# A change to a kernel

A Trainium2 kernel in raw Bass. Each change is traced through the code before it is run; then its result is given, and at the end why.

## The inputs

From the reference program:

~~~python
D_MODEL = 1024
BATCH = 1
SEQ = 256
DEPTH = 2
N_MIXERS = 2
N_SSM_LAYERS = (DEPTH + 1) // 2
N_ATT_LAYERS = DEPTH // 2
SSM_WIDTH = D_MODEL // 2
SSM_CH = 16
SSM_GROUPS = SSM_WIDTH // SSM_CH
SSM_STATE = 64
DT_MIN, DT_MAX = 1e-3, 1e-1
HEAD_DIM = 64
N_HEADS = D_MODEL // HEAD_DIM
N_KV_HEADS = N_HEADS // 4
KV_GROUP = N_HEADS // N_KV_HEADS
IDX_HEADS = max(4, D_MODEL // 128)
IDX_DIM = 64
TOPK_MAX = 256
Q_BLOCK = 128
ROPE_THETA = 10000.0
ATT_SPLITS = (N_HEADS * HEAD_DIM, N_KV_HEADS * HEAD_DIM, N_KV_HEADS * HEAD_DIM,
              IDX_HEADS * IDX_DIM, IDX_DIM, IDX_HEADS)
ATT_IN_COLS = sum(ATT_SPLITS)
D_FF = 4 * D_MODEL
NORM_EPS = 1e-6
DEPTH_2 = 1
SSD_EXPAND = 2
D_INNER = SSD_EXPAND * D_MODEL
SSD_HEAD_DIM = 64
SSD_HEADS = D_INNER // SSD_HEAD_DIM
SSD_GROUPS = 8
D_STATE = 128
SSD_CONV = 4
SSD_CHUNK = 128
SSD_CONV_DIM = D_INNER + 2 * SSD_GROUPS * D_STATE
SSD_NORM_GROUP = D_INNER // SSD_GROUPS
ATTN_WINDOWS = (128, 512, 2048)
ATTN_BLOCK = 128
def setup_inputs(seed=0):
    out = dict(first_inputs(seed))
    for name, value in second_inputs(seed + 1).items():
        if name != "x":
            out[name + "_2"] = value
    return out
def setup_inputs(seed=0):
    import zlib
    import numpy as np
    out = dict(_drawn_inputs(seed))
    spreads = {}
    factors = {'ssm_lam_re': 49.958,
     'norm1_g_2': 2.832,
     'ssd_conv_b_2': 8.0,
     'd_skip_2': 21.654,
     'ssd_norm_g_2': 4.318,
     'q_norm_g_2': 8.0,
     'k_norm_g_2': 8.0,
     'norm2_g_2': 3.214,
     'ffn_conv_b_2': 8.0}
    for name, (base, spread) in spreads.items():
        noise = np.random.default_rng([zlib.crc32(name.encode()), seed]).standard_normal(out[name].shape)
        drawn = base * np.exp(spread * noise) if base else spread * noise
        out[name] = __import__('jax').numpy.asarray(drawn.astype(out[name].dtype))
    for name, factor in factors.items():
        out[name] = (out[name] * factor).astype(out[name].dtype)
    return out
~~~

## The kernel

This version passes the check below. Parts that the changes do not touch are left out, as marked.

~~~python
import concourse.bass as bass
from concourse import mybir
from contextlib import ExitStack
import numpy as np
F32 = mybir.dt.float32
F32R = mybir.dt.float32r
BF16 = mybir.dt.bfloat16
I32 = mybir.dt.int32
ALU = mybir.AluOpType
ACT = mybir.ActivationFunctionType
AXIS = mybir.AxisListType
P = 128
# ... lines 13 to 55 left out
P_ATT, P_B2, P_SSD, P_WOUT2 = 37, 82, 111, 143
class Ring:
    def __init__(self):
        self.n, self.uses, self.off = 0, [0] * 4, 0
    def next(self):
        s, k, n = self.n % 4, self.uses[self.n % 4] + self.off, self.n + self.off * 4
        self.n += 1
        self.uses[s] += 1
        return s, k, n
# ... lines 65 to 83 left out
def build(nc, ins, out):
    ctx = ExitStack()
    with ctx:
# ... lines 87 to 89 left out
        def S(name):
            if name not in sems:
                sems[name] = ctx.enter_context(nc.semaphore(name))
            return sems[name]
# ... lines 94 to 118 left out
        rstd = sb("rstd", [P, 2])
        arena = sb("arena", [P, 19456])
        acc = ctx.enter_context(nc.psum_tensor("acc", [P, TB, D], F32))
        wk = ctx.enter_context(nc.psum_tensor("wk", [P, 4, 512], F32))
        accf = acc[:, :, :].rearrange("p a n -> p (a n)")
        def carve(at, *shape):
            n = int(np.prod(shape))
            v = arena[:, at:at + n]
            if len(shape) == 2:
                return v.rearrange("p (a b) -> p a b", a=shape[0])
            if len(shape) == 3:
                return v.rearrange("p (a b c) -> p a b c", a=shape[0], b=shape[1])
            return v
        ident = cst[:, C_ID:C_ID + P]
        cosT = cst[:, C_COS:C_COS + 128].rearrange("p (b d) -> p b d", b=TB)
        sinT = cst[:, C_SIN:C_SIN + 128].rearrange("p (b d) -> p b d", b=TB)
        dilm = cst[:, C_DIL:C_DIL + 768].rearrange("p (g n) -> p g n", g=3)
        def pcol(block, r):
            return cols[:, block, r:r + 1]
        def halves(t, tb, n):
            return t[:, tb, n * 512:(n + 1) * 512]
        wt5 = carve(0, ST, 2, P)
        cq5 = carve(4096, 2, ST, CL * 32)
        ct5 = carve(8192, 2, ST, 32)
        w5 = carve(9216, 2, ST, CL * 32)
        e5 = carve(13312, ST, 3, NC)
        sm5 = carve(16384, 24, 16)
        brow = carve(0, 2, 2048)
        craw = carve(17280, 2, 4, 64)
        cpad = carve(17792, 2, 4, P)
        rows = carve(18816, 5, P)
        lp = carve(0, 4, 2, 512)
        m5 = carve(9216, ST, P)
        zf = carve(11264, 4, SEQ)
        z2f = carve(12288, 4, SEQ)
        btmp = [carve(13312 + n * 1024, ST, CL * 16) for n in range(3)] + [
            y[:, 1, :].rearrange("p (i n) -> p i n", i=ST)]
        gt5 = carve(14336, 4, SEQ)
        dd5 = carve(16768, ST, 32)[0:32]
        cc5 = carve(17280, 2, ST, 16)
        ctmp = [carve(17792, ST, CL * 16), btmp[3]]
        z5 = carve(18816, 512)
        u5 = y[:, 0, :].rearrange("p (i c) -> p i c", i=ST)
        mag4 = gpost[:, :].rearrange("p (i c) -> p i c", i=ST)
        bps = accf[:, 1536:2048].rearrange("p (r c i) -> p r i c", r=2, c=CH)
        pw5 = sb("pw5", [P, 2, 5, 16])
        gw5 = sb("gw5", [P, 2, 4, 16])
        drow = sb("drow", [16, 32])
        dcol = sb("dcol", [32, 16])
        pair = sb("pair", [1, 64])
        pairb = sb("pairb", [P, 32])
        alog = sb("alog", [P, SH])
        dtb = sb("dtb", [P, SH])
        squared = carve(13312, 2, 512)
        relu_b = carve(0, 2, 512)
        sq_b = carve(1024, 2, 512)
        v1 = carve(0, TB, KW)
        p1 = carve(512, 3, 512)
        pT1 = carve(2048, 2, 512)
        qT1 = carve(4240, 8, SEQ)
        kT1 = carve(6288, 4, SEQ)
        qiT = carve(7312, 4, SEQ)
        kiT = carve(8336, SEQ)
# ... lines 182 to 188 stand in the diff
        qk2 = carve(0, TB, AW)
        v2 = carve(3072, TB, AW)
        qT2 = carve(6144, 12, SEQ)
        kT2 = carve(9216, 12, SEQ)
        p2 = carve(0, 3, 768)
        pT2 = [carve(2304, 768), gpost[:, 0:768]]
        sqh = y[:, :, :].rearrange("p b n -> p (b n)").rearrange("p (u m) -> p u m", u=2)
        g_ssd = carve(12288, TB, D)
        dt_tok = carve(14336, TB, SH)
        a_tok = carve(14400, TB, SH)
        sp1 = carve(14464, TB, SH)
        sp2 = carve(14528, TB, SH)
        sp3 = carve(14592, TB, SH)
        hv2 = carve(14656, 16)
        ht2 = carve(14680, 16)
        hr2 = carve(14704, 16)
        zc = carve(0, 2, 2, SEQ)
        zt = carve(1024, 2, 2, SEQ)
        xpad = carve(2048, 2, 260)
        xconv = carve(2568, 2, SEQ)
        xtanh = carve(3080, 2, SEQ)
        xsc = carve(3592, 2, 2, SEQ)
        bcpad = carve(4616, 2, 260)
        bconv = carve(5136, 2, SEQ)
        btanh = carve(5648, 2, SEQ)
        bcc = carve(6160, 2, 2, SEQ)
        Lm = carve(7184, 4, 384)
        Xt = carve(8720, TB, SEQ)
        cbs = carve(9232, 384)
        yz = carve(9616, 2, 2, SEQ)
        sq2 = carve(10640, 2, SEQ)
        gv_ = carve(11152, SEQ)
        gt_ = carve(11408, SEQ)
        gr_ = carve(11664, SEQ)
        yn = carve(14900, 2, SEQ)
        fconv = carve(1040, 2, 2, SEQ)
        ftanh = carve(2064, 2, SEQ)
        fhid = carve(2576, 2, SEQ)
        wkf = wk[:, :, :].rearrange("p b n -> p (b n)")
        yf = y[:, :, :].rearrange("p b n -> p (b n)")
        small = sb("small", [P, 2, 4, 4])
        top8 = sb("top8", [P, 8])
        wi_s = sb("wi_s", [P, TB, IH])
        block = ctx.enter_context(nc.Block())
        def kview(w):
            return w.rearrange("(k p) n -> p k n", p=P)
        w1 = [kview(ins["mlp_w1"][l]) for l in range(2)]
        w2 = [kview(ins["mlp_w2"][l]) for l in range(2)]
        sw_in, sw_glu, sw_out = (kview(ins[n][0]) for n in ("ssm_w_in", "ssm_w_glu", "ssm_w_out"))
        aw_in, aw_out = kview(ins["att_w_in"][0]), kview(ins["att_w_out"][0])
        w_in2, w_ssd, w_atp, w_out2, w_up, w_dn = (
            kview(ins[n][0]) for n in ("w_in_2", "w_ssd_proj_2", "w_attn_proj_2", "w_out_2", "w_up_2", "w_down_2"))
        @block.sync
        def _(sp):
            ring = Ring()
            def load(a, b, shape):
                first = ring.n < 2
                s, _, piece = ring.next()
                rows_k, n = shape
                for part, src in zip("ab", (a, b)):
                    if not first:
                        sp.wait_ge(S(f"lo_{part}"), piece - 1)
                    dst = raw[:, s % 2, "ab".index(part), 0:rows_k * n]
# ... lines 252 to 347 left out
        SMALL = {P_ATT + 2: 8 * ATT_TAIL, P_B2 + 2: 8 * SH}
# ... lines 349 to 353 left out
        def low_part(eng, tensor_tensor, ring, part, n):
            s, _, piece = ring.next()
            m = n // 2
            cs = slice(0, m) if part == "a" else slice(m, n)
            eng.wait_ge(S(f"hi_{part}"), piece + 1)
            tensor_tensor(LO[:, s, cs], raw[:, s % 2, "ab".index(part), 0:m], HI[:, s, cs].bitcast(F32),
                          ALU.subtract).then_inc(S(f"lo_{part}"), 1)
        def rotate(eng, link, work, x, heads, tb, outs):
            r1, r2 = (work[:, u, 0:heads * HD].rearrange("p (a d) -> p a d", d=HD) for u in range(2))
            eng.tensor_tensor(r1, x, cosT[:, tb, :].unsqueeze(1).to_broadcast([P, heads, HD]), ALU.mult)
            eng.tensor_tensor(r2[:, :, 0:32], x[:, :, 32:64], sinT[:, tb, 0:32].unsqueeze(1).to_broadcast([P, heads, 32]),
                              ALU.mult)
            link(eng.tensor_tensor(r2[:, :, 32:64], x[:, :, 0:32],
                                   sinT[:, tb, 32:64].unsqueeze(1).to_broadcast([P, heads, 32]), ALU.mult))
            for o in outs:
                last = eng.tensor_tensor(o, r1, r2, ALU.add)
            return last
        def heads_of(t, c0, heads):
            return t[:, c0:c0 + heads * HD].rearrange("p (a d) -> p a d", d=HD)
        def o1_bank(n):
            return accf[:, 1024 + (n % 2) * 512:1536 + (n % 2) * 512] if n < 6 else wk[:, n % 2, :]
        def doubled(tb, c0, heads):
            v = roped[:, tb, c0:c0 + heads * 2 * HD].rearrange("p (a u d) -> p a u d", u=2, d=HD)
            return [v[:, :, u, :] for u in range(2)]
        @block.gpsimd
        def _(pool):
            ring = Ring()
            steps = Steps(pool, S("pool_step"))
            G = nc.gpsimd
            nc.gpsimd.memset(ones[:, :], 1.0)
            steps.link(G.memset(half[:, :], -0.5))
            def row_rstd(e):
                for tb in range(TB):
                    cs = slice(tb, tb + 1)
                    pool.wait_ge(S("ssq_ready"), 2 * (TB * e + tb) + 2)
                    steps.link(G.tensor_scalar(nv[:, cs], ssq[:, tb, 0:1], ssq[:, tb, 1:2], EPS, ALU.add, ALU.add))
                    G.tensor_tensor(rstd[:, cs], nv[:, cs], half[:, cs], ALU.pow).then_inc(S("rstd_ready"), 1)
            def upto(n):
                while ring.n <= n:
                    low_part(pool, nc.gpsimd.tensor_tensor, ring, "b", size(ring.n))
            def loop(turns, per, first):
                with pool.Fori(0, turns) as i:
                    ring.enter(i, per)
                    for j in range(4 * per):
                        low_part(pool, nc.gpsimd.tensor_tensor, ring, "b", size(first + j))
                ring.leave(turns)
            G.memset(w5[:, :, :, :], 0.0)
            G.memset(cq5[:, :, :, :], 0.0).then_inc(S("zero5_ready"), 1)
            row_rstd(0)
            pool.wait_ge(S("mag5_ready"), 1)
            G.memset(mag4[:, :, 0:1], 0.0)
            G.tensor_copy(mag4[:, :, 1:NC], sm5[:, 10, :].unsqueeze(2).to_broadcast([P, ST, NC - 1]))\
                .then_inc(S("mag4_ready"), 1)
            upto(0)
            pool.wait_ge(S("kk_psum"), 1)
            for k in range(3):
                G.memset(m5[32 * k:32 * k + 32, :, 0:32 * (3 - k)], 0.0).then_inc(S("m5_zero"), 1)
                pool.wait_ge(S("m5_zero"), k + 1)
            while ring.n <= 4:
                ring.next()
            pool.wait_ge(S("lo_b"), 5)
            upto(6)
            row_rstd(1)
            row_rstd(2)
            upto(8)
            upto(5)
            loop(7, 1, 9)
# ... lines 421 to 426 stand in the diff
            upto(P_ATT + 16)
            loop(7, 1, P_ATT + 17)
            upto(P_B2 + 1)
            row_rstd(7)
            row_rstd(8)
            upto(P_SSD + 5)
            while ring.n <= P_WOUT2:
                ring.next()
            pool.wait_ge(S("lo_b"), P_WOUT2 + 1)
            upto(P_WOUT2 + 5)
            row_rstd(9)
            upto(P_WOUT2 + 8)
            loop(9, 1, P_WOUT2 + 9)
            upto(P_WOUT2 + 4 + 43)
        def bank2(c):
            return 2 * ((c + (c > 0)) % 2)
        def last2(c):
            return P_B2 + 2 * c + 1 + (c > 0)
        @block.tensor
        def _(pe):
            ring = Ring()
            mm = nc.tensor.matmul
            def arrived():
                s, _, piece = ring.next()
                pe.wait_ge(S("lo_a"), piece + 1)
                pe.wait_ge(S("lo_b"), piece + 1)
                return s
            def used(ins):
                ins.then_inc(S("piece_done"), 1)
            def three(o, lh, ll, rh, rl, start, stop, skip=False):
                mm(o, lh, rh, start=start, stop=False, skip_group_check=skip)
                mm(o, lh, rl, start=False, stop=False, skip_group_check=skip)
                return mm(o, ll, rh, start=False, stop=stop, skip_group_check=skip)
            def ch_major(s, bank, paired=False, norm=None):
                for j in range(2):
                    for k in range(KD):
                        w = (j * KD + k) * P if paired else k * 256 + j * P
                        if norm is not None and j == 0:
                            xT_wait(norm, 1, k)
                        last = three(wk[:, bank, j * SEQ:(j + 1) * SEQ], HI[:, s, w:w + P], LO[:, s, w:w + P],
                                     XH[:, k, :], XL[:, k, :], k == 0, k == KD - 1)
                return last
            def tok_major(s, outs, k0, kt, n, start, stop, norm=None, first=None):
                for tb in range(TB):
                    for k in range(kt):
                        ts = slice(tb * P, (tb + 1) * P)
                        if norm is not None:
                            xT_wait(norm, tb, k0 + k)
                        if n < P and k % 4 == 0:
                            keep_busy(accf[:, 1536:2048], 1)
                        last = three(outs(tb), XH[:, k0 + k, ts], XL[:, k0 + k, ts], HI[:, s, k * n:(k + 1) * n],
                                     LO[:, s, k * n:(k + 1) * n], start and k == 0, stop and k == kt - 1)
                    if tb == 0 and first:
                        last.then_inc(S(first), 1)
                return last
            def keep_busy(o, n):
                for _ in range(n):
                    mm(o, zero_bf[:, 0:P], zero_bf[:, :], start=True, stop=True, skip_group_check=True)
            def clear_acc():
                for q in range(4):
                    mm(accf[:, q * 512:(q + 1) * 512], zero_bf[:, 0:P], zero_bf[:, :], start=True, stop=False,
                       skip_group_check=True)
            def down(s, tiles, last_group, kt=2, first=False, norm=None):
# ... lines 490 to 684 left out
            def index(job):
                tb, h0, nh = IJOBS[job]
                if job >= 2:
                    pe.wait_ge(S("rel_read"), job - 1)
                K = P * (tb + 1)
                for b in range(nh):
                    hd = h0 + 2 * b
                    hs = slice(64 * (hd % 2), 64 * (hd % 2) + 64)
                    o = 1024 + (job % 2) * 512 + b * K
                    last = mm(accf[:, o:o + K], qiT[hs, hd // 2, tb * P:(tb + 1) * P], kiT[hs, 0:K], start=True, stop=True)
# ... lines 695 to 731 left out
            def scores1(n):
                tb, h0, nh = JOBS1[n]
                K = P * (tb + 1)
# ... lines 735 to 739 left out
                for b in range(nh):
                    hd = h0 + 2 * b
                    hs = slice(64 * (hd % 2), 64 * (hd % 2) + 64)
                    o = wk[:, 2 + n % 2, b * K:(b + 1) * K]
                    last = mm(o, qT1[hs, hd // 2, tb * P:(tb + 1) * P], kT1[hs, hd // 4, 0:K], start=True, stop=True)
# ... lines 745 to 767 left out
            N1 = len(JOBS1)
# ... lines 769 to 783 left out
            for n in range(N1 + 1):
                if n + 2 < N1:
                    scores1(n + 2)
                if n < N1:
                    transposed1(n)
                if n >= N1 - 1:
                    if n == N1 - 1:
                        pe.wait_ge(S("o1_lo"), N1 // 2)
                    out_slots.append(arrived())
                    out_half(out_slots[-1], n - N1 + 1, 1)
# ... lines 794 to 799 left out
            pe.wait_ge(S("o1_lo"), N1)
# ... lines 801 to 857 left out
            def scores2(n):
                hd, tb = JOBS2[n]
                K = P * (tb + 1)
# ... lines 861 to 863 left out
                for gi in range(3):
                    o = (n % 2) * 1024 + gi * K
                    last = mm(wkf[:, o:o + K], qT2[hs, gi * 4 + hd // 2, tb * P:(tb + 1) * P],
                              kT2[hs, gi * 4 + hd // 2, 0:K], start=True, stop=True)
# ... lines 868 to 1048 left out
        def _(act):
# ... lines 1050 to 1061 left out
            def hi_next():
                m = size(ring.n) // 2
                s, k, n = ring.next()
# ... lines 1065 to 1069 left out
            def hi_to(n):
                while ring.n <= n:
                    hi_next()
# ... lines 1073 to 1115 left out
            hi_to(0)
            xT_high(0)
            hi_to(1)
# ... lines 1119 to 1173 left out
            hi_to(3)
            act.wait_ge(S("late_in"), 16 * N_LATE)
            A(alog[:, :], alog[:, :], ACT.Exp).then_inc(S("alog_ready"), 1)
            for b in range(2):
                act.wait_ge(S("x5_used"), 2 * b + 2)
                act.wait_ge(S("x5_ready"), 2 * b + 2)
                yc = accf[:, 512 * b:512 * b + 512].rearrange("p (q j c) -> p q j c", q=2, j=4)
                for j in range(4):
                    for o in range(CL):
                        last = A(zf[32 * j:32 * j + 32, 2 * b:2 * b + 2, o * NC:(o + 1) * NC], yc[32 * o:32 * o + 32, :, j, :],
                                 ACT.Gelu_apprx_tanh)
                steps.link(last)
                A(XH[:, 2 * b:2 * b + 2, :], zf[:, 2 * b:2 * b + 2, :], ACT.Copy).then_inc(S("z_hi"), 1)
            hi_to(4)
            load_gpost(0)
            act.wait_ge(S("glu_psum"), 1)
            for b in range(2):
                if b == 1:
                    done(2)
                A(gt5[:, 2 * b:2 * b + 2, :], wk[:, b, :].rearrange("p (j t) -> p j t", j=2), ACT.Tanh, scale=0.5)\
                    .then_inc(S("gt5_ready"), 1)
            for b in range(2):
                act.wait_ge(S("z2_ready"), b + 1)
                A(XH[:, 4 + 2 * b:6 + 2 * b, :].rearrange("p q (c t) -> p q c t", t=CL),
                  z2f[:, 2 * b:2 * b + 2, :].rearrange("p q (t c) -> p q c t", t=CL), ACT.Copy, scale=0.5)\
                    .then_inc(S("z2_hi"), 1)
            hi_to(6)
            post(1, 4)
            def mlp(layer, first):
                pre(2 * layer)
                xT_high(1 + 2 * layer)
                base = layer * MC
                def hidden(c, par, piece):
                    done(piece)
                    if not (isinstance(c, int) and c + base < 2):
                        act.wait_ge(S("hid_lo"), c + base - 1)
                    A(relu_b[:, par, :], wk[:, par, :], ACT.Relu).then_inc(S("hid_read"), 1)
                    act.wait_ge(S("hid_read"), c + base + 1)
                    A(HH[:, par, :, :], relu_b[:, par, :].rearrange("p (j t) -> p j t", j=2), ACT.Square)\
                        .then_inc(S("hid_hi"), 1)
                hi_to(first + 3)
                hidden(0, 0, first)
                def turn(c, piece):
                    hi_next()
                    hidden(c + 1, 1, piece)
                    hi_next()
                    hi_next()
                    hidden(c + 2, 0, piece + 2)
                    hi_next()
                turn(0, first + 1)
                with act.Fori(0, MC // 2 - 2) as i:
                    ring.enter(i, 1)
                    turn(i * 2 + 2, i * 4 + (first + 5))
                ring.leave(MC // 2 - 2)
                hi_to(first + 2 * MC)
                hidden(MC - 1, 1, first + 2 * MC - 3)
                hi_to(first + 2 * MC + 1)
                post(2 + 2 * layer, first + 2 * MC - 1)
            mlp(0, 5)
            pre(1)
            xT_high(2)
            def tile_evac(n, dst):
                act.wait_ge(S("qkT_psum"), n + 1)
                b, t = dst.shape[1], dst.shape[2]
                A(dst, accf[:, (n % 2) * 512:(n % 2) * 512 + b * t].rearrange("p (b t) -> p b t", b=b), ACT.Copy)\
# ... lines 1239 to 1247 stand in the diff
            tile_evac(1, qiT[:, :, P:SEQ])
            tile_evac(2, kiT[:, :].rearrange("p (b t) -> p b t", b=TB))
            hi_to(P_ATT + 7)
            act.wait_ge(S("k_roped"), 2)
            A(v1[:, :, :], wk[:, 0:2, KW:2 * KW], ACT.Copy).then_inc(S("v_read"), 1)
            index_relu(0)
            index_relu(1)
# ... lines 1255 to 1261 stand in the diff
            tile_evac(4, kT1[:, :, P:SEQ])
            hi_to(P_ATT + 10)
            tile_evac(5, qT1[:, 0:4, 0:P])
            tile_evac(6, qT1[:, 0:4, P:SEQ])
            hi_to(P_ATT + 11)
            def late_queries():
                act.wait_ge(S("q1T_psum"), 1)
                for tb in range(TB):
                    last = A(qT1[:, 4:8, tb * P:(tb + 1) * P], wk[:, tb, :].rearrange("p (b t) -> p b t", b=4), ACT.Copy)
                last.then_inc(S("q1T_read"), 1)
            def exps1(n):
                tb, h0, nh = JOBS1[n]
                K = P * (tb + 1)
                act.wait_ge(S("m1_ready"), n + 1)
                for b in range(nh):
                    ks = slice(b * K, (b + 1) * K)
                    last = A(p1[:, n % 3, ks], p1[:, n % 3, ks], ACT.Exp, bias=small[:, n % 2, 1, b:b + 1], scale=HD ** -0.5,
                             accum_out=small[:, n % 2, 2, b:b + 1])
                last.then_inc(S("e1_ready"), 1)
            def copies1(n):
                act.wait_ge(S("pT1_psum"), n + 1)
                A(pT1[:, n % 2, :], accf[:, (n % 2) * 512:(n % 2 + 1) * 512], ACT.Copy).then_inc(S("pT1_ready"), 1)
            def o1_high(n):
                tb, h0, nh = JOBS1[n]
                act.wait_ge(S("o1_psum"), n + 1)
                o = o1_bank(n)
                hs = slice(64 * (h0 % 2), 64 * (h0 % 2) + 64)
                A((OH if h0 < 8 else XH)[hs, h0 // 2:h0 // 2 + nh, tb * P:(tb + 1) * P],
                  o[hs, 0:nh * P].rearrange("p (a t) -> p a t", t=P), ACT.Copy).then_inc(S("o1_hi"), 1)
            N1 = len(JOBS1)
            exps1(0)
            exps1(1)
            for n in range(N1 + 1):
                if n < N1:
# ... lines 1296 to 1302 stand in the diff
                if n + 2 < N1:
                    exps1(n + 2)
            o1_high(N1 - 1)
            hi_to(P_ATT + 14)
            post(3, P_ATT + 12)
            mlp(1, P_ATT + 13)
            pre(3)
            xT_high(4)
            def qk_evac(c):
                gcol = pcol(2, R_QG if c < 3 else R_KG)
                dst, t = (qT2 if c < 3 else kT2), c % 3
                for tb in range(TB):
                    n = TB * (c if c < 3 else c - 3) + tb
                    act.wait_ge(S("qkT2_psum"), n + 1)
                    A(dst[:, 4 * t:4 * t + 4, tb * P:(tb + 1) * P],
                      accf[:, (n % 2) * 512:(n % 2 + 1) * 512].rearrange("p (b t) -> p b t", b=4), ACT.Copy,
                      scale=gcol).then_inc(S("qkT2_read"), 1)
            for c in range(9):
                hi_to(last2(c) + 3)
                done(last2(c))
                if 3 <= c < 6:
                    for tb in range(TB):
                        last = A(v2[:, tb, (c - 3) * 512:(c - 2) * 512], wk[:, bank2(c) + tb, :], ACT.Copy)
                    last.then_inc(S("v2_read"), 1)
                else:
                    j = c if c < 3 else c - 3
                    if j >= 2:
                        act.wait_ge(S("qk2_normed"), j - 1)
                    A(sqh[:, j % 2, :], wk[:, bank2(c):bank2(c) + 2, :].rearrange("p b n -> p (b n)"), ACT.Square)\
                        .then_inc(S("qk2_sq"), 1)
                if c == 0:
                    hi_to(last2(1) + 2)
                    act.wait_ge(S("sp_arg"), 1)
                    A(sp2[:, :, :], sp2[:, :, :], ACT.Exp).then_inc(S("sp_exp"), 1)
                elif not 3 <= c - 1 < 6:
                    qk_evac(c - 1)
            act.wait_ge(S("cs_psum"), 1)
            for n in range(3):
                last = A(gpall[:, :, G_NB + 4 * n:G_NB + 4 * n + 4],
                         accf[:, 1024 + n * 32:1024 + (n + 1) * 32].rearrange("p (g m) -> p g m", g=SG),
                         ACT.Copy, scale=(-1.0 if n < 2 else 1.0))
            last.then_inc(S("cs_read"), 1)
            hi_to(P_B2 + 22)
            def exps2(n):
                hd, tb = JOBS2[n]
                act.wait_ge(S("m2_ready"), n + 1)
                s = p2[:, n % 3, 0:3 * P * (tb + 1)]
                A(s, s, ACT.Exp, bias=small[:, n % 2, 1, 0:1], scale=HD ** -0.5,
                  accum_out=small[:, n % 2, 2, 0:1]).then_inc(S("e2_ready"), 1)
            def copies2(n):
                hd, tb = JOBS2[n]
                w = 3 * P * (tb + 1)
                act.wait_ge(S("pT2_psum"), n + 1)
                A(pT2[n % 2][:, 0:w], accf[:, 0:w], ACT.Copy).then_inc(S("pT2_ready"), 1)
            def o2_high(j):
                hd, tb = JOBS2[2 * j + 1]
                act.wait_ge(S("o2_psum"), j + 1)
                A(OH[:, hd // 2, tb * P:(tb + 1) * P], accf[:, 1024:1024 + P], ACT.Copy).then_inc(S("o2_hi"), 1)
            def gate_evac(c):
                done(P_B2 + 19 + c)
                dst = g_ssd if c < 4 else y
                A(dst[:, :, (c % 4) * 256:(c % 4 + 1) * 256],
                  accf[:, 1536:2048].rearrange("p (b n) -> p b n", b=TB), ACT.Tanh, scale=0.5)\
                    .then_inc(S("gate_read"), 1)
# ... lines 1367 to 1371 left out
            for n in range(N2 + 1):
# ... lines 1373 to 1378 left out
                if n < 14 and n % 2 == 0:
                    hi_to(P_B2 + 19 + n // 2 + 4)
                elif n < 14:
                    gate_evac(1 + n // 2)
            hi_to(P_SSD + 1)
            act.wait_ge(S("merged_attn"), 1)
            hi_to(P_SSD + 2)
# ... lines 1386 to 1464 left out
            hi_to(P_WOUT2 + 2)
            xT_high(5)
            first = P_WOUT2 + 4
            hi_to(first + 1)
            pre(4)
            xT_high(6)
            hi_to(first + 2)
# ... lines 1472 to 1491 left out
            for c in range(FC):
                last_tap(c)
                hi_to(down_piece(c) - 1)
                gate_tanh(c)
                hi_to(down_piece(c))
                hidden_high(c)
        @block.vector
        def _(dve):
# ... lines 1500 to 1506 left out
            def lo_to(n):
                while ring.n <= n:
                    lo_next()
            def lo_both():
                s, _, piece = ring.next()
                for part, cs in (("a", slice(0, 1024)), ("b", slice(1024, 2048))):
                    dve.wait_ge(S(f"hi_{part}"), piece + 1)
                    TT(LO[:, s, cs], raw[:, s % 2, "ab".index(part), :], HI[:, s, cs].bitcast(F32),
                       ALU.subtract).then_inc(S(f"lo_{part}"), 1)
# ... lines 1516 to 1583 left out
            lo_to(0)
# ... lines 1585 to 1619 left out
            dve.wait_ge(S("lo_b"), 1)
            lo_both()
# ... lines 1622 to 1691 left out
            lo_both()
            z_low(0)
            lo_both()
# ... lines 1695 to 1707 left out
            lo_both()
            lo_to(5)
            dve.wait_ge(S("consts_in"), 16)
            V.tensor_copy(neg_bf[:, :], cst[:, C_NEGT:C_NEGT + P])
            cw = cols[:, 1, :].rearrange("p (k t) -> p k t", k=4)
            for j in range(2):
                TS(gpall[:, :, G_WX + j:G_WX + 8:2], cw[:, :, j:16:2].rearrange("p k g -> p g k"), 0.5, None, ALU.mult)
                TS(gpall[:, :, G_BX + j], cols[:, 2, R_CB + j:R_CB + 16:2], 0.5, None, ALU.mult)
                V.tensor_copy(gpall[:, :, G_NG + j], cols[:, 2, R_SN + j:R_SN + 16:2])
                V.tensor_copy(gpall[:, :, G_D + j], pairb[:, 16 + j:32:2])
            TS(gpall[:, :, G_WB:G_WB + 4], cw[:, :, 16:24].rearrange("p k g -> p g k"), 0.5, None, ALU.mult)
            TS(gpall[:, :, G_WC:G_WC + 4], cw[:, :, 24:32].rearrange("p k g -> p g k"), 0.5, None, ALU.mult)
            TS(gpall[:, :, G_BB], cols[:, 2, R_CB + 16:R_CB + 24], 0.5, None, ALU.mult)
            TS(gpall[:, :, G_BC], cols[:, 2, R_CB + 24:R_CB + 32], 0.5, None, ALU.mult)
            for j, f in enumerate((0.5, 1.0)):
                for k in range(3):
                    blk, at = (3, k * 44) if k < 2 else (4, 0)
                    TS(fpall[:, :, 4 * j + k], cols[:, blk, at + FC * j:at + FC * (j + 1)], f, None, ALU.mult)
                last = TS(fpall[:, :, 4 * j + 3], cols[:, 2, R_FB + FC * j:R_FB + FC * (j + 1)], f, None, ALU.mult)
            link(last)
            lo_to(6)
            post(0, 1)
            def mlp(layer, first):
                pre(1 + 2 * layer, 2 + 4 * layer)
                xT_low(1 + 2 * layer)
                base = layer * MC
                def hidden(c, par):
                    dve.wait_ge(S("hid_read"), c + base + 1)
                    link(TT(sq_b[:, par, :], relu_b[:, par, :], relu_b[:, par, :], ALU.mult))
                    dve.wait_ge(S("hid_hi"), c + base + 1)
                    TT(HL[:, par, :, :], sq_b[:, par, :].rearrange("p (j t) -> p j t", j=2),
                       HH[:, par, :, :].bitcast(F32), ALU.subtract).then_inc(S("hid_lo"), 1)
                lo_to(first + 3)
                hidden(0, 0)
                with dve.Fori(0, (MC - 2) // 2) as i:
                    ring.enter(i, 1)
                    steps.enter(i, 2)
                    lo_next()
                    hidden(i * 2 + 1, 1)
                    lo_next()
                    lo_next()
                    hidden(i * 2 + 2, 0)
                    lo_next()
                ring.leave((MC - 2) // 2)
                steps.leave((MC - 2) // 2)
                lo_to(first + 2 * MC)
                hidden(MC - 1, 1)
                lo_to(first + 2 * MC + 1)
                post(2 * layer + 1, 3 + 4 * layer)
            mlp(0, 5)
            pre(2, 4)
            xT_low(2)
            lo_to(P_ATT + 4)
            def rotated(work, src, c0, heads, tb, outs, sem, n):
                rotate(V, link, work, heads_of(src, c0, heads), heads, tb, outs).then_inc(S(sem), 1)
                dve.wait_ge(S(sem), n)
            def projected(n, tb, last_piece):
                if tb == 0:
                    dve.wait_ge(S("pj_tb0"), n)
                else:
                    done(last_piece)
            for tb in range(TB):
                projected(1, tb, P_ATT + 1)
                rotated(rope_i, wk[:, tb, :], 0, IH, tb, [heads_of(roped[:, tb, :], 1536, IH)], "qi_roped", tb + 1)
            done(P_ATT + 2)
# ... lines 1773 to 1779 stand in the diff
                    rotated(rope_k, wk[:, tb, :], 0, NKV, tb, doubled(tb, QW, NKV), "k_roped", tb + 1)
            def rotate_queries(c):
                for tb in range(TB):
# ... lines 1783 to 1790 stand in the diff
                sc, lf, kp = score[:, tb, 0:K], left[:, tb, 0:K], keep[:, tb, 0:K]
                for job, (jtb, h0, nh) in enumerate(IJOBS):
                    if jtb != tb:
                        continue
# ... lines 1795 to 1801 stand in the diff
                            link(ins_)
                    ins_.then_inc(S("rel_used"), 1)
                    dve.wait_ge(S("rel_used"), job + 1)
                link(TT(sc[:, K - P:K], sc[:, K - P:K], caus, ALU.add))
                src = sc
                for turn in range(TOPK // 8):
                    link(V.max(top8[:, :], src))
                    link(V.match_replace(lf, top8[:, :], src, TAKEN))
                    src = lf
# ... lines 1811 to 1819 stand in the diff
                dve.wait_ge(S("s1_psum"), n + 1)
                if n >= 3:
                    dve.wait_ge(S("pT1_psum"), n - 2)
                s = p1[:, n % 3, :].rearrange("p (a k) -> p a k", a=nh)
                TT(s, wk[:, 2 + n % 2, :].rearrange("p (a k) -> p a k", a=nh),
                   keep[:, tb, 0:K].unsqueeze(1).to_broadcast([P, nh, K]), ALU.add).then_inc(S("s1_read"), 1)
                dve.wait_ge(S("s1_read"), n + 1)
                link(V.tensor_reduce(small[:, n % 2, 0, 0:nh], s, AXIS.X, ALU.max))
                TS(small[:, n % 2, 1, 0:nh], small[:, n % 2, 0, 0:nh], -HD ** -0.5, None, ALU.mult)\
                    .then_inc(S("m1_ready"), 1)
            def normed1(n):
                tb, h0, nh = JOBS1[n]
                K = P * (tb + 1)
                dve.wait_ge(S("e1_ready"), n + 1)
                link(V.reciprocal(small[:, n % 2, 3, 0:nh], small[:, n % 2, 2, 0:nh]))
                s = p1[:, n % 3, :].rearrange("p (a k) -> p a k", a=nh)
                TT(s, s, small[:, n % 2, 3, 0:nh].unsqueeze(2).to_broadcast([P, nh, K]), ALU.mult)\
                    .then_inc(S("p1_ready"), 1)
            def o1_low(n):
                tb, h0, nh = JOBS1[n]
                dve.wait_ge(S("o1_hi"), n + 1)
                o = o1_bank(n)
                ts = slice(tb * P, (tb + 1) * P)
                hs = slice(64 * (h0 % 2), 64 * (h0 % 2) + 64)
                hi, lo = (OH, OL) if h0 < 8 else (XH, XL)
                TT(lo[hs, h0 // 2:h0 // 2 + nh, ts], o[hs, 0:nh * P].rearrange("p (a t) -> p a t", t=P),
                   hi[hs, h0 // 2:h0 // 2 + nh, ts].bitcast(F32), ALU.subtract).then_inc(S("o1_lo"), 1)
            N1 = len(JOBS1)
            largest1(0)
            largest1(1)
            normed1(0)
            rotate_queries(1)
# ... lines 1852 to 1858 stand in the diff
                if n >= 2:
                    o1_low(n - 2)
            o1_low(N1 - 1)
            lo_to(P_ATT + 14)
            post(2, 5)
            mlp(1, P_ATT + 13)
            pre(4, 8)
            xT_low(4)
            def softplus():
                done(P_B2 + 2)
                for tb in range(TB):
                    last = TT(sp1[:, tb, :], wk[:, 2 + tb, 0:SH], dtb[:, :], ALU.add)
                last.then_inc(S("dt_read"), 1)
                dve.wait_ge(S("dt_read"), 1)
                link(STT(sp2[:, :, :], sp1[:, :, :], -1.0, sp1[:, :, :], ALU.mult, ALU.min))
                TS(sp1[:, :, :], sp1[:, :, :], 0.0, None, ALU.max).then_inc(S("sp_arg"), 1)
                dve.wait_ge(S("sp_exp"), 1)
                link(TS(sp3[:, :, :], sp2[:, :, :], 2.0, None, ALU.add))
                link(V.reciprocal(sp3[:, :, :], sp3[:, :, :]))
                link(TT(sp2[:, :, :], sp2[:, :, :], sp3[:, :, :], ALU.mult))
                link(TT(sp3[:, :, :], sp2[:, :, :], sp2[:, :, :], ALU.mult))
                link(TS(dt_tok[:, :, :], sp3[:, :, :], 2.0 / 17, 2.0 / 15, ALU.mult, ALU.add))
                for n in (13, 11, 9, 7, 5, 3, 1):
                    link(TT(dt_tok[:, :, :], dt_tok[:, :, :], sp3[:, :, :], ALU.mult))
                    link(TS(dt_tok[:, :, :], dt_tok[:, :, :], 2.0 / n, None, ALU.add))
                link(TT(dt_tok[:, :, :], dt_tok[:, :, :], sp2[:, :, :], ALU.mult))
                link(TT(dt_tok[:, :, :], dt_tok[:, :, :], sp1[:, :, :], ALU.add))
                dve.wait_ge(S("alog_ready"), 1)
                for tb in range(TB):
                    last = STT(a_tok[:, tb, :], dt_tok[:, tb, :], -1.0, alog[:, :], ALU.mult, ALU.mult)
                last.then_inc(S("a_ready"), 1)
                dve.wait_ge(S("a_ready"), 1)
                for tb in range(TB):
                    for at, t in ((G_DT, dt_tok), (G_A, a_tok)):
                        last = V.tensor_copy(gpall[:, :, at + 4 * tb:at + 4 * tb + 4],
                                             t[:, tb, :].rearrange("p (g m) -> p g m", g=SG))
                link(last)
            def head_norm(c):
                j, t = (c if c < 3 else c - 3), c % 3
                dve.wait_ge(S("qk2_sq"), j + 1)
                link(V.tensor_reduce(hv2[:, :], sqh[:, j % 2, :].rearrange("p (a d) -> p a d", d=HD), AXIS.X, ALU.add))
                link(TS(hv2[:, :], hv2[:, :], 1.0 / HD, EPS, ALU.mult, ALU.add))
                rsqrt(hv2[:, :], ht2[:, :], hr2[:, :])
                for tb in range(TB):
                    last = TT(qk2[:, tb, t * 512:(t + 1) * 512].rearrange("p (a d) -> p a d", d=HD),
                              wk[:, bank2(c) + tb, :].rearrange("p (a d) -> p a d", d=HD),
                              hr2[:, 8 * tb:8 * tb + 8].unsqueeze(2).to_broadcast([P, 8, HD]), ALU.mult)
                last.then_inc(S("qk2_normed"), 1)
            for c in range(9):
                lo_to(last2(c) + 3)
                if not 3 <= c < 6:
                    head_norm(c)
                if c == 0:
                    softplus()
            lo_to(P_B2 + 22)
            def masked2(n):
                hd, tb = JOBS2[n]
                K = P * (tb + 1)
                dve.wait_ge(S("s2_psum"), n + 1)
                if n >= 3:
                    dve.wait_ge(S("pT2_psum"), n - 2)
                s = p2[:, n % 3, 0:3 * K]
                o = (n % 2) * 1024
                TT(s.rearrange("p (g k) -> p g k", g=3), wkf[:, o:o + 3 * K].rearrange("p (g k) -> p g k", g=3),
                   dilm[:, :, SEQ - K:SEQ], ALU.add).then_inc(S("s2_read"), 1)
# ... lines 1924 to 1943 left out
            for n in range(N2 + 1):
# ... lines 1945 to 1950 left out
                if n < 14 and n % 2 == 0:
                    lo_to(P_B2 + 19 + n // 2 + 4)
            lo_to(P_SSD + 1)
# ... lines 1954 to 1962 left out
            lo_to(P_SSD + 2)
# ... lines 1964 to 1972 left out
            def one(v, at):
                return v[:, at:at + 1]
# ... lines 1975 to 2018 left out
            def ssd_step(g, par, ssd, fin):
                gpn = gp[:, par, :]
                low = lo_both if ssd else lo_next
# ... lines 2022 to 2052 left out
            dve.wait_ge(S("lo_b"), P_SSD + 6)
# ... lines 2054 to 2072 left out
            lo_to(P_WOUT2 + 1)
# ... lines 2074 to 2084 left out
            lo_to(P_WOUT2 + 2)
            first = P_WOUT2 + 4
            lo_to(first + 1)
# ... lines 2088 to 2096 left out
            lo_to(first + 2)
# ... lines 2098 to 2117 left out
            for c in range(FC):
                earlier_taps(c)
                lo_to(down_piece(c) - 1)
                gated_hidden(c)
                lo_to(down_piece(c))
# ... lines 2123 to 2138 left out
def late_loads(ins, rows, pair, alog, dtb, drow):
# ... lines 2140 to 2151 left out
    for at, name in ((R_QG, "q_norm_g_2"), (R_KG, "k_norm_g_2")):
        for part in range(2):
            loads.append((rows[at:at + 1, 2, 64 * part:64 * part + 64], ins[name]))
# ... lines 2155 to 2201 left out
~~~

## The check

Each version is built for the chip and then run in the instruction-level simulator with its race detector on. The run must end, and the outputs must be finite and agree with the reference within bounds. A version can fail by a data race, a semaphore race, a deadlock, NaN or inf, wrong values, a read of memory that it has not written, or a refusal by the build. The simulator fills memory that was never written with NaN and refuses most reads of bytes that still belong to an earlier tile.

## Change 1, to the kernel above

~~~diff
--- before.py
+++ after.py
@@ -182,7 +182,7 @@
         roped = carve(11152, TB, 2176)
         rope_i = carve(9616, 2, 576)
         rope_q, rope_k = y[:, 0, :].rearrange("p (u n) -> p u n", u=2), y[:, 1, 0:512].rearrange("p (u n) -> p u n", u=2)
-        rel = carve(8592, 2, 512)
+        rel = [carve(at, 512) for at in (8592, 9104, 3072, 3584)]
         score = carve(9616, TB, SEQ)
         left = carve(10128, TB, SEQ)
         keep = carve(10640, SEQ).bitcast(BF16).rearrange("p (b t) -> p b t", b=TB)
@@ -421,6 +421,10 @@
             upto(P_ATT + 1)
             row_rstd(3)
             row_rstd(4)
+            upto(P_ATT + 4)
+            while ring.n <= P_ATT + 9:
+                ring.next()
+            pool.wait_ge(S("lo_b"), P_ATT + 10)
             upto(P_ATT + 14)
             row_rstd(5)
             row_rstd(6)
@@ -1239,9 +1243,9 @@
                     .then_inc(S("qkT_read"), 1)
             def index_relu(job):
                 act.wait_ge(S("rel_psum"), job + 1)
-                if job >= 2:
-                    act.wait_ge(S("rel_used"), job - 1)
-                A(rel[:, job % 2, :], accf[:, 1024 + (job % 2) * 512:1536 + (job % 2) * 512], ACT.Relu)\
+                if job >= 4:
+                    act.wait_ge(S("rel_used"), job - 3)
+                A(rel[job % 4], accf[:, 1024 + (job % 2) * 512:1536 + (job % 2) * 512], ACT.Relu)\
                     .then_inc(S("rel_read"), 1)
             hi_to(P_ATT + 6)
             tile_evac(0, qiT[:, :, 0:P])
@@ -1255,7 +1259,6 @@
             hi_to(P_ATT + 8)
             index_relu(2)
             index_relu(3)
-            hi_to(P_ATT + 9)
             index_relu(4)
             index_relu(5)
             tile_evac(3, kT1[:, :, 0:P])
@@ -1296,7 +1299,7 @@
                     copies1(n)
                 if n >= 2:
                     o1_high(n - 2)
-                if n == 1:
+                if n == 6:
                     hi_to(P_ATT + 12)
                 if n == 2:
                     late_queries()
@@ -1773,7 +1776,9 @@
             link(TS(wi_s[:, :, :], wk[:, 2:4, HD:HD + IH], (IH ** -0.5) * (HD ** -0.5), None, ALU.mult))
             for tb in range(TB):
                 rotated(rope_i, wk[:, 2 + tb, :], 0, 1, tb, doubled(tb, 2048, 1), "ki_roped", tb + 1)
-            lo_to(P_ATT + 6)
+            dve.wait_ge(S("lo_b"), P_ATT + 5)
+            lo_both()
+            lo_both()
             def rotate_keys():
                 for tb in range(TB):
                     projected(2, tb, P_ATT + 4)
@@ -1783,8 +1788,9 @@
                     projected(3 + c, tb, P_ATT + 6 + 2 * c)
                     rotated(rope_q, wk[:, 2 - 2 * c + tb, :], 0, 8, tb, [heads_of(roped[:, tb, :], c * 512, 8)],
                             "q_roped", TB * c + tb + 1)
+            lo_both()
             rotate_keys()
-            lo_to(P_ATT + 7)
+            lo_both()
             caus = cst[:, C_CAUS:C_CAUS + P]
             for tb in range(TB):
                 K = P * (tb + 1)
@@ -1795,7 +1801,7 @@
                     dve.wait_ge(S("rel_read"), job + 1)
                     for b in range(nh):
                         hd = h0 + 2 * b
-                        r = rel[:, job % 2, b * K:(b + 1) * K]
+                        r = rel[job % 4][:, b * K:(b + 1) * K]
                         w = wi_s[:, tb, hd:hd + 1]
                         ins_ = TS(sc, r, w, None, ALU.mult) if hd == 0 else STT(sc, r, w, sc, ALU.mult, ALU.add)
                         if b < nh - 1:
@@ -1811,9 +1817,8 @@
                 link(TS(kp, lf, -2e38, NEG, ALU.is_gt, ALU.mult))
                 link(TT(kp[:, K - P:K], kp[:, K - P:K], caus, ALU.add))
                 if tb == 0:
-                    lo_to(P_ATT + 9)
                     rotate_queries(0)
-            lo_to(P_ATT + 10)
+                    lo_both()
             def largest1(n):
                 tb, h0, nh = JOBS1[n]
                 K = P * (tb + 1)
@@ -1852,7 +1857,7 @@
             for n in range(N1 + 1):
                 if n + 2 < N1:
                     largest1(n + 2)
-                if n in (N1 - 2, N1 - 1):
+                if n in (2, N1 - 2, N1 - 1):
                     lo_next()
                 if n + 1 < N1:
                     normed1(n + 1)
~~~

### Trace

1. Hunks in order.
 - `rel` becomes a list of four 512-column arena slices at 8592, 9104, 3072 and 3584.
 - Pool adds `upto(P_ATT + 4)`, skips pieces through `P_ATT + 9`, and waits on `lo_b`.
 - `index_relu` uses slot `job % 4` and waits `rel_used >= job - 3` from job 4.
 - ACT drops `hi_to(P_ATT + 9)`.
 - ACT moves `hi_to(P_ATT + 12)` from n == 1 to n == 6.
 - DVE replaces `lo_to(P_ATT + 6)` by a `lo_b` wait and two `lo_both`.
 - One `lo_both` goes in before `rotate_keys`, and one after it replaces `lo_to(P_ATT + 7)`.
 - The relu reads use `rel[job % 4]`.
 - `lo_to(P_ATT + 9)` and `lo_to(P_ATT + 10)` go, with a `lo_both` after `rotate_queries(0)`.
 - The loop's `lo_next` runs at n in (2, N1-2, N1-1).

2. Piece numbers on DVE, with P_ATT = 37. `lo_to(P_ATT + 4)` ends with piece 41, so the ring stands at 42. The five `lo_both` calls take 42, 43, 44, 45 and 46; the one under `if tb == 0` runs once. `lo_next` then takes 47 at n = 2, 48 at N1-2 and 49 at N1-1. `lo_to(P_ATT + 14)` takes 50 and 51, and `mlp(1, P_ATT+13)` continues from 52 as before.

3. Piece numbers on Pool. `upto(38)`, then `upto(41)`; the skip `while ring.n <= P_ATT + 9` passes 42 to 46, which is five pieces. It resumes at 47 with `upto(51)`. No b half is done twice or left out.

4. Can the two producers of `lo_b` race? DVE first executes `dve.wait_ge(S("lo_b"), P_ATT + 5)`, value 42, which is reached only when pieces 0 to 41 have their b halves. Pool increments nothing more until `pool.wait_ge(S("lo_b"), P_ATT + 10)`, value 47, meaning DVE's five are in. The value sequence has one owner at each moment, so each `piece + 1` threshold has one meaning.

5. Shape of `lo_both`: it hard-codes halves of 1024 columns. `SMALL` names 39 and 82, neither in 42 to 46. The query projection is 8 × 1024 = 8192 columns per partition, four pieces of 2048 (42 to 45), and 46 begins the output weight. Widths agree.

6. Does `lo_both` overwrite an LO slot that PE still reads? Piece 46 takes slot 2, last used by 42. The b half waits `hi_b >= 47`, as the a half waits `hi_a`. The body of `hi_next` is left out; its HI slot has the same index and the same readers on PE as the LO slot, and this dependency of low on high is unchanged, only the engine of the b half differs. The prior Pool write of piece 38 in slot 2 lies before the `lo_b >= 42` wait.

7. Does `rel` at 3072..4096 hit a live tile? Attention tiles are `v1` 0..512, `p1` 512..2048, `pT1` 2048..3072, `qT1` 4240..6288, `kT1` 6288..7312, `qiT` to 8336 and `kiT` to 8592. The new slices lie between `pT1` and `qT1`. The mlp uses `relu_b` and `sq_b`, 0..2048. Earlier `lp` and `wt5` belong to the first mixer, with a whole mlp in between; `v2` at 3072 is written after the second mlp. The first two slices end at 9616, as the old `rel` did. No overlap appears in the printed carves.

8. Reuse of `rel`. The jobs: eight heads in 512 columns give two jobs for tb 0 (four heads of 128) and four for tb 1 (two heads of 256). Jobs 0 to 3 write slots 0 to 3 with no earlier reader. Job 4 waits `rel_used >= 1`, job 0's read of slot 0; job 5 waits 2, job 1's read of slot 1. DVE reads after `rel_read >= job + 1`, slot `job % 4`. All four slots are written in full, 512 columns, before a read. The operand is a plain 2-D SBUF slice, legal for both engines. The PSUM side is still guarded by PE's `rel_read` wait with `job % 2`.

9. Can `lo_both` of 44, now before `rotate_keys`, deadlock? It needs hi 44. ACT issues that in `hi_to(P_ATT + 7)`, ahead of its `k_roped` wait, after `tile_evac` 0 to 2. Those need `qi_roped` and `ki_roped`, already signalled by DVE. The raw slot for 44 needs lo 42, which DVE has done. PE's transposes are in left-out lines; PE cannot have `arrived()` for 44 ahead of tile 2, since hi 44 follows that evacuation. Nothing printed leads back to `k_roped`.

10. Piece 45: hi 45 in `hi_to(P_ATT + 8)` follows `index_relu(0)` and `(1)`, which need `k_roped >= 2` and index jobs 0 and 1. DVE has run `rotate_keys` by then. This closes.

11. Piece 46, the tightest: DVE stops in `lo_both` before tb 1's jobs. ACT must first pass relus 2 to 5 and `tile_evac` 3 and 4. Relus 2 and 3 no longer wait on DVE; 4 and 5 need `rel_used` 1 and 2, both from tb 0's jobs, which precede. With the old two slots, relu 4 would have needed `rel_used` 3, behind this very stop; the four slots break that cycle. Index jobs 4 and 5 need `rel_read` 3 and 4, from ACT. Key tiles need `k_roped`, done. Even if PE mixes query transposes in, `rotate_queries(0)` also precedes. Load 46 needs lo 44, done.

12. Pieces 47 and 48: load 47 needs lo 45, and load 48 needs lo 46, for ACT's `hi_to(P_ATT + 11)`. Both are done by DVE ahead of `largest1(0)` without waiting on later ACT work.

13. Piece 49: its load needs lo 47, now done at DVE n = 2, with b from Pool after hi 47. Could ACT have stalled DVE first? At the old n == 1 ACT would wait on DVE n = 2. At n == 6 ACT has issued `exps1` through 7 before the wait. DVE n = 2 needs `largest1(4)` and hi 47, both independent of ACT turn 6's weight wait. DVE consumes 49 at n = 11, with 16 heads giving N1 = 12. PE's printed `arrived()` in this loop begins at N1 - 1, by when lo 47 is out.

14. Forecast. No fault is found. The riskiest change is the stop for piece 46 inside tb 0; the line `act.wait_ge(S("rel_used"), job - 3)` together with four slots lets ACT reach hi 46. The `lo_b` handovers at 42 and 47 close the semaphore question. Left-out PE ordering is the remaining uncertainty. The version should pass.

Verdict before the run: it passes the check (chance of passing: 87 in 100).

### Result

The version passed the check. It also gave the right result on a Trainium2 chip.

## Why change 1 passed

A near version deadlocked:

~~~text
DeadlockException: Deadlock detected!
simulate(): machine quiescent with 33 timeline(s) still parked — deadlock:
  core 0 I-229: parked on SemWait { wait: SyncWait { sync_type: semaphore, id: 112, ant_name: Some("lo_a"), wait_mode: sem_ge_imm, wait_value: Some(48), wait_reg: None }, receive_overhead_ns: 0 }
  core 0 I-2597: parked on SemWait { wait: SyncWait { sync_type: semaphore, id: 164, ant_name: Some("p1_ready"), wait_mode: sem_ge_imm, wait_value: Some(4), wait_reg: None }, receive_overhead_ns: 12 }
[cut]
~~~

From that version to this one:

~~~diff
--- before.py
+++ after.py
@@ -1300,5 +1300,5 @@
                 if n >= 2:
                     o1_high(n - 2)
-                if n == 1:
+                if n == 6:
                     hi_to(P_ATT + 12)
                 if n == 2:
@@ -1858,5 +1858,5 @@
                 if n + 2 < N1:
                     largest1(n + 2)
-                if n in (N1 - 3, N1 - 2, N1 - 1):
+                if n in (2, N1 - 2, N1 - 1):
                     lo_next()
                 if n + 1 < N1:
~~~

The tightest place is piece 49, fetched while ACT is inside its attention loop. Its load waits `piece - 1`, so `lo_a` and `lo_b` must reach 48: the low parts of piece 47 must be out. The old kernel made the a half before the loop with `lo_to(P_ATT + 10)`, which the change removes. Now `if n in (2, N1 - 2, N1 - 1):` makes the a half at DVE turn 2, before `normed1(3)`. DVE needs nothing there that follows ACT's `hi_to(P_ATT + 12)`, which now comes at turn 6, after `exps1(7)`.

The near version made the a half of piece 47 at `N1 - 3`, turn 9 if N1 is 12, while ACT asked for piece 49 at turn 1, ahead of `exps1(3)`. DVE's `normed1(3)` at turn 2 then waits for `e1_ready` 4, which that exp would give. The message fits: I-229, likely the load of piece 49, waits for `lo_a` 48; I-2597, likely PE, waits for `p1_ready` 4, which `normed1(3)` gives.

By the code, moving only ACT's line would still stick: `normed1(8)`, at DVE turn 7, needs `exps1(8)`, which follows that line in ACT turn 6 (not run). The rule comes from the code: an engine must not wait for a piece whose load needs a low part queued behind that engine's own later work.

The trace in hindsight. Step 13 decided it: load 49 "needs lo 47, now done at DVE n = 2", with ACT's exps through 7 already issued. This is the cycle the near version met.

Step 5 is false at "`SMALL` names 39 and 82": `P_B2 + 2` is 84. Neither lies in 42 to 46, so its finding stands.

Step 5's piece widths, step 6 (`hi_next`), step 8's job list, and the PE order in steps 9 and 11 rest on left-out lines. The passing run settles those doubts for the simulator, and the chip's right result is reported separately.

To carry over. When a change delays the low part of a streamed weight piece into a loop, find the later load that waits on it and check that the engine waiting for that load has already issued everything the delayed step needs.
